# A change to a kernel

A Trainium2 kernel in Tile for eight cores. Each change is traced through the code before it is run; then its result is given, and at the end why.

## The inputs

From the reference program:

~~~python
D_MODEL = 1024
BATCH = 1
SEQ = 512
DEPTH = 1
MIX_WIDTH = D_MODEL
HEAD_DIM = 64
A_WIDTH = D_MODEL // 4
B_WIDTH = D_MODEL // 2
C_WIDTH = D_MODEL // 4
A_HEADS = A_WIDTH // HEAD_DIM
B_HEADS = B_WIDTH // HEAD_DIM
C_GROUPS = C_WIDTH // HEAD_DIM
IN_COLS = 2 * A_WIDTH + 3 * B_WIDTH + 2 * C_WIDTH
CHUNK = 128
MOBA_BLOCK = 256
MOBA_TOPK = 3
Q_BLK = 64
CONV_WIDTH = 31
MEM_LEN = 256
X_HEADS = 4
X_HEAD_DIM = D_MODEL // X_HEADS
D_FF = 4 * D_MODEL
EPS = 1e-6
kernel_name = "hymba_style_gmlp_moba_conformer_hybrid"
_drawn_inputs = setup_float32
def setup_float32(seed: int = 0) -> dict:
    key = jax.random.key(0)
    ks = jax.random.split(key, 24)
    f32 = jnp.float32
    L = DEPTH
    def nrm(k, shape, scale):
        return jax.random.normal(k, shape, f32) * scale
    def gain(k, shape):
        return 1.0 + 0.05 * jax.random.normal(k, shape, f32)
    return {
        "x": nrm(ks[0], (BATCH, SEQ, D_MODEL), 1.0),
        "mem": nrm(ks[1], (BATCH, MEM_LEN, D_MODEL), 1.0),
        "pre_mix_g": gain(ks[2], (L, D_MODEL)),
        "w_in": nrm(ks[3], (L, D_MODEL, IN_COLS), D_MODEL ** -0.5),
        "gate_ln_g": gain(ks[4], (L, A_WIDTH)),
        "gate_ln_b": nrm(ks[5], (L, A_WIDTH), 0.02),
        "w_s": nrm(ks[6], (L, A_HEADS, CHUNK, CHUNK), CHUNK ** -0.5),
        "b_s": nrm(ks[7], (L, A_HEADS, CHUNK), 0.02),
        "w_dw": nrm(ks[8], (L, CONV_WIDTH, C_WIDTH), CONV_WIDTH ** -0.5),
        "b_dw": nrm(ks[9], (L, C_WIDTH), 0.02),
        "conv_gn_g": gain(ks[10], (L, C_WIDTH)),
        "conv_gn_b": nrm(ks[11], (L, C_WIDTH), 0.02),
        "w_out": nrm(ks[12], (L, MIX_WIDTH, D_MODEL), MIX_WIDTH ** -0.5),
        "post_mix_g": gain(ks[13], (L, D_MODEL)),
        "pre_x_g": gain(ks[14], (L, D_MODEL)),
        "mem_g": gain(ks[15], (L, D_MODEL)),
        "w_xq": nrm(ks[16], (L, D_MODEL, D_MODEL), D_MODEL ** -0.5),
        "w_xkv": nrm(ks[17], (L, D_MODEL, 2 * D_MODEL), D_MODEL ** -0.5),
        "w_xo": nrm(ks[18], (L, D_MODEL, D_MODEL), D_MODEL ** -0.5),
        "post_x_g": gain(ks[19], (L, D_MODEL)),
        "pre_ffn_g": gain(ks[20], (L, D_MODEL)),
        "w_ff1": nrm(ks[21], (L, D_MODEL, D_FF), D_MODEL ** -0.5),
        "w_ff2": nrm(ks[22], (L, D_FF, D_MODEL), D_FF ** -0.5),
        "post_ffn_g": gain(ks[23], (L, D_MODEL)),
    }
def setup_float32(seed=0):
    import zlib
    import numpy as np
    out = dict(_drawn_inputs(seed))
    spreads = {}
    factors = {'gate_ln_g': 3.277, 'gate_ln_b': 6.839, 'b_s': 5.301, 'b_dw': 2.715, 'conv_gn_b': 5.599}
    for name, (base, spread) in spreads.items():
        noise = np.random.default_rng([zlib.crc32(name.encode()), seed]).standard_normal(out[name].shape)
        drawn = base * np.exp(spread * noise) if base else spread * noise
        out[name] = __import__('jax').numpy.asarray(drawn.astype(out[name].dtype))
    for name, factor in factors.items():
        out[name] = (out[name] * factor).astype(out[name].dtype)
    return out
def setup_inputs():
    return {k: jnp.asarray(v).astype(jnp.bfloat16) for k, v in setup_float32(0).items()}
~~~

## The kernel

This version passes the check below.

~~~python
import numpy as np
import ml_dtypes
from concourse import bass, mybir
AXES = ("core_a", "core_b", "hbm")
G8 = [list(range(8))]
NEG = -1.0e30
EPS = 1e-6
def input_shard_spec():
    return {
        "w_xkv": (None, None, AXES),
        "w_ff1": (None, None, AXES),
        "w_ff2": (None, AXES, None),
    }
def _consts():
    bf = ml_dtypes.bfloat16
    i = np.arange(128)
    eye = np.eye(128)
    mask_q = np.where(i[None, :] <= i[:, None], 0.0, NEG)
    mask_k = np.where(i[:, None] <= i[None, :], 0.0, NEG)
    ones = np.ones((128, 128))
    blk64 = (i[:, None] // 64 == i[None, :] // 64) / 64.0
    blk8 = (i[:, None] // 8 == i[None, :] // 8) / 1024.0
    tril = (i[:, None] <= i[None, :]).astype(np.float64)
    sel = np.zeros((128, 128))
    for m in range(128):
        sel[32 + m % 8, m] = 1.0
    sele = np.zeros((128, 128))
    for m in range(16):
        sele[2 * m, m] = 0.5
    for m in range(3):
        sele[32 + m, 16 + m] = 1.0
    cen = np.eye(64) - 1.0 / 64
    ca = np.concatenate([eye, ones], axis=1).astype(bf)
    cb = np.concatenate([mask_q, mask_k, blk64, blk8, tril, sel], axis=1).astype(bf)
    kaug = np.zeros((8, 2, 512))
    perm = np.zeros((8, 128, 128))
    t = np.arange(512)
    for h in range(8):
        slope8 = 8.0 * 2.0 ** -(h + 1)
        kaug[h, 0] = slope8 * 256 * (t // 256)
        kaug[h, 1] = slope8 * (t % 256)
        par = h % 2
        for m in range(64):
            src = m if par == 0 else (m + 32) % 64
            perm[h, [src, 64 + src], 64 + m] = 1.0
            perm[h, [src, 64 + src], 0:64] = cen[m]
    return ca, cb, kaug.astype(bf), perm.astype(bf), sele[:, 0:32].astype(bf)
def kernel(tc, ins, outs):
    nc = tc.nc
    bf = mybir.dt.bfloat16
    f32 = mybir.dt.float32
    AL = mybir.AluOpType
    AF = mybir.ActivationFunctionType
    ET = mybir.EngineType
    X = mybir.AxisListType.X
    V, S, T, P, Y = nc.vector, nc.scalar, nc.tensor, nc.gpsimd, nc.sync
    ds = bass.ds
    ca_np, cb_np, kaug_np, perm_np, sele_np = _consts()
    c_ca = nc.inline_tensor(ca_np, name="c_ca")
    c_cb = nc.inline_tensor(cb_np, name="c_cb")
    c_kaug = nc.inline_tensor(kaug_np, name="c_kaug")
    c_perm = nc.inline_tensor(perm_np, name="c_perm")
    c_sele = nc.inline_tensor(sele_np, name="c_sele")
    x_d = ins["x"][0]
    w_in = ins["w_in"][0].rearrange("(k p) c -> p k c", p=128)
    def gate(later, earlier):
        tc.add_manual_dep(later.ins, earlier.ins.name,
                          mybir.DependencyInfo(mybir.DependencyClass.Sync, mybir.DependencyReason.DATA), reason="load order")
    with tc.sbuf_pool(name="sb", bufs=1) as sb, tc.sbuf_pool(name="wk", bufs=2) as wk, \
            tc.psum_pool(name="ps", bufs=1) as ps:
        def t(shape, dt, name):
            return sb.tile(shape, dt, name=name)
        def bank(name, shape=None):
            return ps.tile(shape or [128, 512], f32, tag="p", bufs=7, name=name)
        bsa = t([128, 8, 24], f32, "bsa")
        yall = t([128, 8, 64], bf, "yall")
        mT = t([128, 256, 8], bf, "mT")
        kv = t([128, 8, 512], bf, "kv")
        pieces = [(0, 1), (1, 3), (3, 8)]
        x2a = [t([128, 8, b - a, 64], bf, f"x2a{a}") for a, b in pieces]
        part = [t([128, 8, 128], bf, f"part{c}") for c in range(4)]
        oa = [t([128, 1024], bf, f"oa{c}") for c in range(3)] + [t([64, 1024], bf, f"oa{c}") for c in (3, 4)]
        landing = [bsa, mT, yall, kv, *x2a, *part, *oa]
        with tc.manual_schedule(engines={ET.PE, ET.Activation, ET.DVE, ET.SP, ET.Pool}), \
                tc.collective(replica_groups=G8, shared_outs=[b[:] for b in landing], sems=len(landing)) as cc:
            def exchange(dst, dst_ap, src_ap, **kw):
                j = next(n for n, b in enumerate(landing) if b is dst)
                inc = cc.remote_dma_broadcast_einops(dst_ap, src_ap, remote_sem=cc.sems[j], **kw)
                cc.wait_inc(cc.sems[j], inc, acquire=[dst[:]])
            ca = t([128, 2, 128], bf, "ca")
            eye, ones = ca[:, 0, :], ca[:, 1, :]
            xt = [t([128, 1024], bf, f"x{i}") for i in range(4)]
            vecs = t([128, 128], bf, "vecs")
            cvec = t([128, 128], bf, "cvec")
            warm = t([128, 512], bf, "warm")
            V.memset(warm[:], 0.0)
            V.memset(cvec[:], 0.0)
            V.memset(vecs[:], 0.0)
            y2 = t([128, 544], bf, "y2")
            V.memset(y2[:], 0.0)
            vaug = t([128, 4, 128], bf, "vaug")
            V.memset(vaug[:], 1.0)
            wcb = t([128, 2], bf, "wcb")
            V.memset(wcb[:], 0.0)
            mean_m = t([128, 128], bf, "mean_m")
            V.memset(mean_m[:], 2.0 ** -10)
            S.dma_start(out=ca[:].rearrange("p a b -> p (a b)"), in_=c_ca[:, :])
            for i in (1, 3):
                S.dma_start(out=xt[i][:], in_=x_d[128 * i:128 * i + 128, :])
            S.preload_act_table_set("natural_log_exp_and_others")
            vec0 = t([8, 128], bf, "vec0")
            Y.dma_start(out=xt[0][:], in_=x_d[0:128, :])
            Y.dma_start(out=vec0[:], in_=ins["pre_mix_g"][0].rearrange("(k p) -> k p", p=128))
            Y.dma_start(out=xt[2][:], in_=x_d[256:384, :])
            pid = nc.sync.partition_id()
            grp = pid // 2
            wva = t([128, 8, 128], bf, "wva")
            Y.dma_start(out=wva[:, :, 0:64], in_=w_in[:, :, ds(pid * 64 + 1536, 64)])
            Y.dma_start(out=wva[:, :, 64:96], in_=w_in[:, :, ds(pid * 32 + 256, 32)])
            Y.dma_start(out=wva[:, :, 96:128], in_=w_in[:, :, ds(pid * 32, 32)])
            wag = t([128, 8, 128], bf, "wag")
            Y.dma_start(out=wag[:, :, 0:64], in_=w_in[:, :, ds(grp * 64 + 2048, 64)])
            Y.dma_start(out=wag[:, :, 64:128], in_=w_in[:, :, ds(grp * 64 + 2304, 64)])
            memo = t([32, 1024], bf, "memo")
            Y.dma_start(out=memo[:], in_=ins["mem"][0][ds(pid * 32, 32), :])
            wqk = t([128, 8, 128], bf, "wqk")
            Y.dma_start(out=wqk[:, :, 0:64], in_=w_in[:, :, ds(pid * 64 + 512, 64)])
            Y.dma_start(out=wqk[:, :, 64:128], in_=w_in[:, :, ds(pid * 64 + 1024, 64)])
            cb = t([128, 6, 128], bf, "cb")
            mask_q, mask_k, blk64, blk8, tril, sel = [cb[:, j, :] for j in range(6)]
            sele = t([128, 32], bf, "sele")
            Y.dma_start(out=cb[:].rearrange("p a b -> p (a b)"), in_=c_cb[:, :])
            qT = t([66, 512], bf, "qT")
            kT = t([66, 512], bf, "kT")
            V.memset(qT[64:66, :], 1.0)
            Y.dma_start(out=kT[64:66, :], in_=c_kaug[ds(pid, 1), :, :].rearrange("a p t -> (a p) t"))
            wkv = t([128, 8, 256], bf, "wkv")
            Y.dma_start(out=wkv[:], in_=ins["w_xkv"][0].rearrange("(k p) c -> p k c", p=128))
            bs = t([1, 128], bf, "bs")
            Y.dma_start(out=bs[:], in_=ins["b_s"][0][ds(grp, 1), :])
            lng = t([128, 32], bf, "lng")
            lnb = t([128, 32], bf, "lnb")
            Y.dma_start(out=lng[:], in_=ins["gate_ln_g"][0:1, ds(pid * 32, 32)].broadcast_to([128, 32]))
            Y.dma_start(out=lnb[:], in_=ins["gate_ln_b"][0:1, ds(pid * 32, 32)].broadcast_to([128, 32]))
            gmr = t([32, 1024], bf, "gmr")
            Y.dma_start(out=gmr[:], in_=ins["mem_g"][0:1, :].broadcast_to([32, 1024]))
            xown = t([64, 1024], bf, "xown")
            Y.dma_start(out=xown[:], in_=x_d[ds(pid * 64, 64), :])
            qid = P.partition_id()
            qgrp = qid // 2
            perm = t([128, 128], bf, "perm")
            P.dma_start(out=cvec[0:31, 0:64], in_=ins["w_dw"][0][:, ds(qgrp * 64, 64)])
            P.dma_start(out=cvec[0:30, 64:128], in_=ins["w_dw"][0][1:31, ds(qgrp * 64, 64)])
            for n, name in enumerate(["b_dw", "conv_gn_g", "conv_gn_b"]):
                P.dma_start(out=cvec[32 + n:33 + n, 0:64], in_=ins[name][0:1, ds(qgrp * 64, 64)])
            P.dma_start(out=perm[:], in_=c_perm[ds(qid, 1), :, :].rearrange("a p t -> (a p) t"))
            P.dma_start(out=sele[:], in_=c_sele[:, :])
            ws = t([128, 128], bf, "ws")
            P.dma_start(out=ws[:], in_=ins["w_s"][0][ds(qgrp, 1), :, :].rearrange("a p t -> (a p) t"))
            wms = [ps.tile([128, 512], f32, tag="w", bufs=1, name="wm")]
            def heat(n):
                for _ in range(n):
                    T.matmul(wms[-1][:], lhsT=warm[:, 0:128], rhs=warm[:], start=True, stop=True)
            heat(8)
            hT = t([128, 8, 512], bf, "hT")
            ss = [t([128, 2], f32, f"ss{i}") for i in range(2)]
            dgr = [t([128, 128], bf, f"dgr{i}") for i in range(4)]
            gmix = t([128, 8], f32, "gmix")
            gp0 = bank("gp0", [128, 8])
            T.matmul(gp0[:], lhsT=vec0[:], rhs=eye[0:8, 0:8], start=True, stop=True)
            heat(3)
            def x_stat(i):
                junk = wk.tile([128, 1024], bf, name="junk")
                acc = ss[i // 2][:, i % 2:i % 2 + 1]
                if i % 2 == 0:
                    V.scalar_tensor_tensor(junk[:], xt[i][:], 2.0 ** -10, xt[i][:], op0=AL.mult, op1=AL.mult, accum_out=acc)
                else:
                    S.activation(junk[:], xt[i][:], AF.Square, scale=1.0 / 32, accum_out=acc)
            def x_rstd(j):
                S.activation(ss[j][:], ss[j][:], AF.Ln, bias=EPS)
                S.activation(ss[j][:], ss[j][:], AF.Exp, scale=-0.5)
                for i in range(2):
                    V.tensor_scalar(dgr[2 * j + i][:], eye, ss[j][:, i:i + 1], None, op0=AL.mult)
            tr = {}
            def x_tr(i):
                pa, pb = bank("tr0"), bank("tr1")
                for k in range(8):
                    T.matmul((pa if k < 4 else pb)[:, 128 * (k % 4):128 * (k % 4) + 128], lhsT=xt[i][:, 128 * k:128 * k + 128],
                             rhs=dgr[i][:], start=(k % 4 == 0), stop=(k % 4 == 3), skip_group_check=True)
                tr[i] = pa, pb
            def x_out(i, h, by, ks=range(4)):
                c = slice(128 * i, 128 * i + 128)
                p = tr[i][h]
                if by is S:
                    for k in ks:
                        S.activation(hT[:, 4 * h + k, c], p[:, 128 * k:128 * k + 128], AF.Copy, scale=gmix[:, 4 * h + k:4 * h + k + 1])
                elif by is P:
                    S.activation(hT[:, 4 * h:4 * h + 4, c], p[:].rearrange("p (k t) -> p k t", k=4), AF.Copy)
                    P.tensor_tensor(hT[:, 4 * h:4 * h + 4, c], hT[:, 4 * h:4 * h + 4, c],
                                    gmix[:, 4 * h:4 * h + 4].unsqueeze(2).broadcast_to([128, 4, 128]), op=AL.mult)
                else:
                    lo, n = ks[0], len(ks)
                    by.tensor_tensor(hT[:, 4 * h + lo:4 * h + lo + n, c], p[:, 128 * lo:128 * (lo + n)].rearrange("p (k t) -> p k t", k=n),
                                     gmix[:, 4 * h + lo:4 * h + lo + n].unsqueeze(2).broadcast_to([128, n, 128]), op=AL.mult)
            vab = []
            def va_mm(i):
                if not vab:
                    vab.append(bank("va"))
                for k in range(8):
                    T.matmul(vab[0][:, 128 * i:128 * i + 128], lhsT=hT[:, k, 128 * i:128 * i + 128], rhs=wva[:, k, :],
                             start=(i == 0 and k == 0), stop=(i == 3 and k == 7), skip_group_check=True)
            ag = []
            th = t([64, 2, 256], f32, "th")
            def ag_mm(h):
                ag.append(bank("ag", [128, 256]))
                for k in range(8):
                    T.matmul(ag[h][:], lhsT=wag[:, k, :], rhs=hT[:, k, 256 * h:256 * h + 256], start=(k == 0), stop=(k == 7))
            def gated(h):
                c = 256 * h
                V.scalar_tensor_tensor(y2[0:64, 32 + c:288 + c], th[:, h, :], 1.0, ag[h][0:64, :], op0=AL.add, op1=AL.mult)
                V.tensor_copy(y2[64:128, 31 + c:287 + c], y2[0:64, 32 + c:288 + c])
            x_stat(0)
            x_stat(1)
            V.tensor_copy(gmix[:], gp0[:])
            x_rstd(0)
            x_stat(3)
            x_stat(2)
            x_tr(0)
            heat(1)
            x_tr(1)
            x_out(0, 1, P)
            x_out(0, 0, V)
            x_rstd(1)
            x_out(1, 1, P)
            heat(2)
            x_out(1, 0, V)
            x_tr(2)
            x_out(2, 1, S)
            x_out(2, 0, V)
            x_tr(3)
            x_out(3, 0, V)
            x_out(3, 1, V)
            S.preload_act_table_set("gelu_and_others")
            va_mm(0)
            va_mm(1)
            ag_mm(0)
            cps = bank("cps", [128, 32])
            T.matmul(cps[:, 0:32], lhsT=cvec[:], rhs=sele[:, 0:32], start=True, stop=True)
            wcol = t([128, 17], f32, "wcol")
            V.tensor_copy(wcol[:], cps[:, 0:17])
            V.tensor_copy(wcb[0:64, 0:2], cps[0:64, 17:19])
            for n, name in enumerate(["post_mix_g", "pre_x_g", "post_x_g", "pre_ffn_g", "post_ffn_g"]):
                P.dma_start(out=vecs[8 * n:8 * n + 8, :], in_=ins[name][0].rearrange("(k p) -> k p", p=128))
            cw = t([128, 17, 64], bf, "cw")
            P.tensor_tensor(cw[:], perm[:, 0:64].unsqueeze(1).broadcast_to([128, 17, 64]),
                            wcol[:].unsqueeze(2).broadcast_to([128, 17, 64]), op=AL.mult)
            ag_mm(1)
            va_mm(2)
            va_mm(3)
            va3 = vab[0][:].rearrange("p (i c) -> p i c", i=4)
            S.activation(th[:, 0, :], ag[0][64:128, :], AF.Tanh, scale=0.5)
            gated(0)
            S.activation(th[:, 1, :], ag[1][64:128, :], AF.Tanh, scale=0.5)
            gated(1)
            mss = t([32, 1], f32, "mss")
            mjunk = wk.tile([128, 1024], bf, name="junk")
            S.activation(mjunk[0:32, :], memo[:], AF.Square, scale=1.0 / 32, accum_out=mss[:])
            vu = t([128, 4, 64], bf, "vu")
            S.activation(vu[:], va3[:, :, 64:128], AF.Gelu)
            S.activation(vaug[:, :, 0:64], va3[:, :, 0:64], AF.Copy)
            S.preload_act_table_set("natural_log_exp_and_others")
            bst = t([128, 4, 6], f32, "bst")
            for i in range(4):
                last_bn = V.bn_stats(bst[:, i, :], vu[:, i, 0:32])
            exchange(bsa, bsa[:], bst[:].rearrange("p a b -> p (a b)"), repeat="R p f -> S p R f")
            P.tensor_tensor(gmr[:], memo[:], gmr[:], op=AL.mult)
            wo = t([128, 8, 1024], bf, "wo")
            w_out = ins["w_out"][0]
            wob = w_out[256:768, :].rearrange("(r p) c -> p r c", p=64)
            woa = w_out[0:256, :].rearrange("(r p) c -> p r c", p=32)
            woc = w_out[768:1024, :].rearrange("(r p) c -> p r c", p=32)
            def load_wo(h):
                rr = slice(4 * h, 4 * h + 4)
                return [Y.dma_start(out=dst, in_=src)
                        for dst, src in ((wo[0:64, rr], wob[:, rr]), (wo[64:96, rr], woa[:, rr]), (wo[96:128, rr], woc[:, rr]))]
            load_wo(0)
            Y.dma_start(out=wo[0:64, 4:8], in_=wob[:, 4:8])
            gate(Y.dma_start(out=wo[64:96, 4:8], in_=woa[:, 4:8]), last_bn)
            Y.dma_start(out=wo[96:128, 4:8], in_=woc[:, 4:8])
            wxq = t([128, 8, 1024], bf, "wxq")
            w_xq = ins["w_xq"][0].rearrange("(k p) c -> p k c", p=128)
            Y.dma_start(out=wxq[:, 0:1], in_=w_xq[:, 0:1])
            qp = []
            def qk_mm(h):
                qp.append([bank("qp", [128, 256]) for j in range(2)])
                for k in range(8):
                    for j in range(2):
                        T.matmul(qp[h][j][64 * j:64 * j + 64, :], lhsT=wqk[:, k, 64 * j:64 * j + 64], rhs=hT[:, k, 256 * h:256 * h + 256],
                                 start=(k == 0), stop=(k == 7), tile_position=(0, 64 * j))
            def qk_out(h):
                c = slice(256 * h, 256 * h + 256)
                V.tensor_copy(kT[0:64, c], qp[h][1][64:128, :])
                if h == 0:
                    V.tensor_copy(qT[0:64, c], qp[h][0][0:64, :])
                else:
                    S.activation(qT[0:64, c], qp[h][0][0:64, :], AF.Copy)
            yT = t([128, 512], bf, "yT")
            att = {}
            def att_s(i):
                c = slice(128 * i, 128 * i + 128)
                n = 128 * (i + 1)
                sp = bank("sp")
                T.matmul(sp[:, 0:n], lhsT=qT[:, c], rhs=kT[:, 0:n], start=True, stop=False, skip_group_check=True)
                T.matmul(sp[:, c], lhsT=eye, rhs=mask_q, start=False, stop=True, skip_group_check=True)
                mx = t([128, 1], f32, f"mx{i}")
                V.reduce_max(mx[:], sp[:, 0:n], axis=X)
                dg = t([128, 128], bf, f"dg{i}")
                V.tensor_scalar(dg[:], eye, mx[:], -1.0, op0=AL.mult, op1=AL.mult)
                att[i] = dg
            def att_t(i):
                c = slice(128 * i, 128 * i + 128)
                n = 128 * (i + 1)
                dg = att[i]
                tp = bank("tp")
                for j in range(i + 1):
                    T.matmul(tp[:, 128 * j:128 * j + 128], lhsT=kT[:, 128 * j:128 * j + 128], rhs=qT[:, c], start=(j == 0), stop=False,
                             skip_group_check=True)
                T.matmul(tp[:, c], lhsT=eye, rhs=mask_k, start=False, stop=False, skip_group_check=True)
                T.matmul(tp[:, 0:n].rearrange("p (j q) -> p j q", q=128), lhsT=ones, rhs=dg[:].unsqueeze(1).broadcast_to([128, i + 1, 128]),
                         start=False, stop=True, skip_group_check=True)
                pT = t([128, 512], bf, f"pT{i}")
                S.activation(pT[:, 0:n], tp[:, 0:n], AF.Exp, scale=0.125)
                att[i] = pT
            def att_v(i, out, first, last):
                pT = att[i]
                for j in range(i + 1):
                    T.matmul(out, lhsT=vaug[:, j, :], rhs=pT[:, 128 * j:128 * j + 128], start=(first and j == 0), stop=(last and j == i),
                             skip_group_check=True)
            cv = ps.tile([128, 256], f32, tag="w", bufs=1, name="cv")
            def conv(lo, hi):
                for m in range(lo, hi):
                    for hf in range(2):
                        T.matmul(cv[64 * hf:64 * hf + 64, :] if m < 16 else cv[64 * hf:64 * hf + 64, :].rearrange("p (a t) -> p a t", a=2),
                                 lhsT=cw[:, m, :], start=(m == 0), stop=(m == 16), tile_position=(0, 64 * hf),
                                 rhs=y2[:, 256 * hf + 2 * m + 2:256 * hf + 2 * m + 258] if m < 16 else
                                 ones.unsqueeze(1).broadcast_to([128, 2, 128]))
            qk_mm(0)
            qk_out(0)
            qk_mm(1)
            small = bank("small", [128, 16])
            for hf in range(2):
                T.matmul(small[64 * hf:64 * hf + 64, 0:2], lhsT=perm[:, 64:128], rhs=wcb[:], start=True, stop=True,
                         tile_position=(0, 64 * hf), skip_group_check=True)
            gnc = t([128, 2], f32, "gnc")
            V.tensor_copy(gnc[:], small[:, 0:2])
            qk_out(1)
            conv(0, 6)
            S.activation(mss[:], mss[:], AF.Ln, bias=EPS)
            S.activation(mss[:], mss[:], AF.Exp, scale=-0.5)
            dm = t([32, 32], bf, "dm")
            V.tensor_scalar(dm[:], eye[0:32, 0:32], mss[:], None, op0=AL.mult)
            att_s(0)
            att_s(1)
            mp = bank("mp", [128, 8, 32])
            for k in range(8):
                T.matmul(mp[:, k, :], lhsT=gmr[:, 128 * k:128 * k + 128], rhs=dm[:], start=(k == 0), stop=(k == 7), skip_group_check=True)
            mo = t([128, 32, 8], bf, "mo")
            last_m = S.activation(mo[:].rearrange("p t k -> p k t"), mp[:], AF.Copy)
            exchange(mT, mT[:].rearrange("p (r t) k -> p r (t k)", r=8), mo[:].rearrange("p t k -> p (t k)"), repeat="R p f -> S p R f")
            for a, b in ((1, 3), (3, 5), (5, 6)):
                gate(Y.dma_start(out=wxq[:, a:b], in_=w_xq[:, a:b]), last_m)
            conv(6, 10)
            mv = t([128, 4, 2], f32, "mv")
            bsa4 = bsa[:].rearrange("p r (i s) -> p i r s", i=4)
            for n in range(4):
                V.bn_aggr(mv[:, n, :], bsa4[:, n])
            rsa = t([128, 4], f32, "rsa")
            S.activation(rsa[:], mv[:, :, 1], AF.Ln, bias=EPS)
            S.activation(rsa[:], rsa[:], AF.Exp, scale=-0.5)
            utp = bank("utp", [32, 512])
            for i in range(4):
                T.matmul(utp[:, 128 * i:128 * i + 128], lhsT=vu[:, i, 32:64], rhs=eye, start=(i == 0), stop=(i == 3), skip_group_check=True)
            uT = t([32, 512], f32, "uT")
            S.activation(uT[:], utp[:], AF.Copy)
            att_s(2)
            att_s(3)
            conv(10, 17)
            sqc = t([128, 256], bf, "sqc")
            S.activation(sqc[:], cv[:], AF.Square)
            att_t(0)
            att_t(1)
            wps = bank("wps", [128, 128])
            T.matmul(wps[:], lhsT=ws[:], rhs=eye, start=True, stop=True)
            wsT = t([128, 128], bf, "wsT")
            vr = bank("vr", [128, 256])
            T.matmul(vr[:], lhsT=blk64, rhs=sqc[:], start=True, stop=True)
            rsc = t([128, 256], f32, "rsc")
            S.activation(rsc[:], vr[:], AF.Ln, bias=EPS)
            S.activation(rsc[:], rsc[:], AF.Exp, scale=-0.5)
            vl = t([128, 4, 32], f32, "vl")
            V.tensor_tensor(vl[:], vu[:, :, 0:32], mv[:, :, 0:1].broadcast_to([128, 4, 32]), op=AL.subtract)
            V.tensor_tensor(vl[:], vl[:], rsa[:].unsqueeze(2).broadcast_to([128, 4, 32]), op=AL.mult)
            vlb = t([128, 4, 32], bf, "vlb")
            P.tensor_tensor(vl[:], vl[:], lng[:].unsqueeze(1).broadcast_to([128, 4, 32]), op=AL.mult)
            P.tensor_tensor(vlb[:], vl[:], lnb[:].unsqueeze(1).broadcast_to([128, 4, 32]), op=AL.add)
            V.tensor_tensor(wsT[:], wps[:], tril, op=AL.mult)
            xc = t([128, 256], f32, "xc")
            V.scalar_tensor_tensor(xc[:], cv[:], gnc[:, 0:1], rsc[:], op0=AL.mult, op1=AL.mult)
            zc = t([128, 256], f32, "zc")
            V.tensor_scalar(zc[:], xc[:], gnc[:, 1:2], -40.0, op0=AL.add, op1=AL.max)
            att_t(2)
            op3 = [bank("op", [128, 384])]
            for i in range(2):
                att_v(i, op3[0][:, 128 * i:128 * i + 128], i == 0, False)
            att_t(3)
            mxp = bank("mxp", [32, 512])
            T.matmul(mxp[:].rearrange("p (i t) -> p i t", i=4), lhsT=ones[0:1, 0:32], rhs=bs[:].unsqueeze(1).broadcast_to([1, 4, 128]),
                     start=True, stop=False, skip_group_check=True)
            for i in range(4):
                T.matmul(mxp[:, 128 * i:128 * i + 128], lhsT=vlb[:, i, :], rhs=wsT[:], start=False, stop=(i == 3), skip_group_check=True)
            att_v(2, op3[0][:, 256:384], False, True)
            op3.append(bank("op", [128, 128]))
            att_v(3, op3[1][:], True, True)
            S.activation(zc[:], zc[:], AF.Exp, scale=-1.0)
            S.activation(zc[:], zc[:], AF.Ln, bias=1.0)
            S.activation(zc[:], zc[:], AF.Exp, scale=-1.0)
            lr012 = t([64, 384], f32, "lr012")
            S.activation(lr012[:], op3[0][64:128, :], AF.Ln)
            S.activation(lr012[:], lr012[:], AF.Exp, scale=-1.0)
            lr3 = t([64, 128], f32, "lr3")
            S.activation(lr3[:], op3[1][64:128, :], AF.Ln)
            S.activation(lr3[:], lr3[:], AF.Exp, scale=-1.0)
            V.tensor_tensor(yT[64:96, :], mxp[:], uT[:], op=AL.mult)
            V.scalar_tensor_tensor(yT[96:128, 0:256], xc[0:32, :], gnc[0:32, 1:2], zc[0:32, :], op0=AL.add, op1=AL.mult)
            V.scalar_tensor_tensor(yT[96:128, 256:512], xc[64:96, :], gnc[64:96, 1:2], zc[64:96, :], op0=AL.add, op1=AL.mult)
            kvs = t([128, 512], bf, "kvs")
            zp = [bank("zp", [128, 256]) for j in range(2)]
            for j in range(2):
                for k in range(8):
                    T.matmul(zp[j][:], lhsT=wkv[:, k, 128 * j:128 * j + 128], rhs=mT[:, :, k], start=(k == 0), stop=(k == 7))
            gps = bank("gps", [128, 64])
            T.matmul(gps[:], lhsT=vecs[:], rhs=eye[:, 0:64], start=True, stop=True)
            g3p = bank("g3p", [128, 128])
            T.matmul(g3p[:], lhsT=sel, rhs=vecs[:], start=True, stop=True)
            xop = bank("xop", [128, 8, 64])
            for k in range(8):
                T.matmul(xop[:, k, :], lhsT=xown[:, 128 * k:128 * k + 128], rhs=eye[0:64, 0:64],
                         start=(k == 0), stop=(k == 7), skip_group_check=True)
            late_y = V.tensor_tensor(yT[0:64, 0:384], op3[0][0:64, :], lr012[:], op=AL.mult)
            last_y = V.tensor_tensor(yT[0:64, 384:512], op3[1][0:64, :], lr3[:], op=AL.mult)
            wms.append(ps.tile([128, 512], f32, tag="w", bufs=1, name="wm"))
            exchange(yall, yall[:], yT[:], rearrange="R p (S t) -> S p R t")
            V.tensor_copy(kvs[:, 0:256], zp[0][:])
            last_kv = S.activation(kvs[:, 256:512], zp[1][:], AF.Copy)
            exchange(kv, kv[:], kvs[:], repeat="R p f -> S p R f")
            wxo = t([128, 8, 1024], bf, "wxo")
            w_xo = ins["w_xo"][0].rearrange("(k p) c -> p k c", p=128)
            gate(Y.dma_start(out=wxq[:, 6:8], in_=w_xq[:, 6:8]), last_kv)
            gc = t([128, 64], f32, "gc")
            V.tensor_copy(gc[:], gps[:])
            g_pm, g_px, g_pox, g_pf = [gc[:, 8 * n:8 * n + 8] for n in range(4)]
            g3 = t([128, 128], f32, "g3")
            V.tensor_copy(g3[:], g3p[:])
            g2f = t([128, 8], f32, "g2f")
            V.tensor_tensor(g2f[:], g_pox, g_pf, op=AL.mult)
            def b8(col, n=64):
                return col.unsqueeze(2).broadcast_to([128, 8, n])
            xo = t([128, 8, 64], bf, "xo")
            S.activation(xo[:], xop[:], AF.Copy)
            for h in range(2):
                for q in range(2):
                    ch = (slice(None), slice(4 * q, 4 * q + 4), slice(512 * h, 512 * h + 512))
                    Y.dma_start(out=wxo[ch], in_=w_xo[ch])
            wf1 = t([128, 8, 512], bf, "wf1")
            Y.dma_start(out=wf1[:], in_=ins["w_ff1"][0].rearrange("(k p) c -> p k c", p=128))
            wf2 = t([128, 4, 1024], bf, "wf2")
            for k in range(6):
                if k < 4:
                    V.tensor_scalar(wxq[:, k, :], wxq[:, k, :], g_px[:, k:k + 1], None, op0=AL.mult)
                else:
                    S.activation(wxq[:, k, :], wxq[:, k, :], AF.Copy, scale=g_px[:, k:k + 1])
            def proj(w, rhs, name, order, between=None):
                yps = [bank(name, [128, 4, 64]) for h in range(2)]
                for n, (h, rs) in enumerate(order):
                    if between is not None and n == 1:
                        between()
                    for r in rs:
                        for m in range(4):
                            T.matmul(yps[h][:, m, :], lhsT=w[:, r, 512 * h + 128 * m:512 * h + 128 * m + 128], rhs=rhs(r),
                                     start=(r == 0 and m == 0), stop=(r == 7 and m == 3), skip_group_check=True)
                return yps
            def b4(col, h):
                return col[:, 4 * h:4 * h + 4].unsqueeze(2).broadcast_to([128, 4, 64])
            def post_norm(yps, gcomb, xgres, og, done, fill, gpost, cuts):
                sq = wk.tile([128, 8, 64], bf, name="sq")
                t1 = [wk.tile([128, 4, 64], bf, name=f"t1{h}") for h in range(2)]
                t2 = None if gpost is None else wk.tile([128, 8, 64], bf, name="t2")
                for h in range(2):
                    S.activation(sq[:, 4 * h:4 * h + 4], yps[h][:], AF.Square)
                    V.tensor_tensor(t1[h][:], yps[h][:], b4(gcomb, h), op=AL.mult)
                fill(0)
                if gpost is not None:
                    V.tensor_tensor(t2[:, 0:4], yps[0][:], b4(gpost, 0), op=AL.mult)
                sp_ = bank("ssp", [128, 64])
                for k in range(8):
                    T.matmul(sp_[:], lhsT=mean_m, rhs=sq[:, k, :], start=(k == 0), stop=(k == 7))
                r = wk.tile([128, 64], f32, name="r")
                S.activation(r[:], sp_[:], AF.Ln, bias=EPS)
                rb = wk.tile([128, 64], bf, name="rb")
                S.activation(rb[:], r[:], AF.Exp, scale=-0.5)
                for n, (a, b) in enumerate(cuts):
                    for h in range(2):
                        lo, hi = max(a, 4 * h), min(b, 4 * h + 4)
                        if lo < hi:
                            tt = t1[h][:, lo - 4 * h:hi - 4 * h]
                            V.tensor_tensor(tt, tt, rb[:].unsqueeze(1).broadcast_to([128, hi - lo, 64]), op=AL.mult)
                            made = V.tensor_tensor(og[n][:, lo - a:hi - a], tt, xgres[:, lo:hi], op=AL.add)
                    done(n, made)
                fill(1)
                if gpost is not None:
                    for k in range(4, 8):
                        S.activation(t2[:, k, :], yps[1][:, k - 4, :], AF.Copy, scale=gpost[:, k:k + 1])
                return rb, t2
            def plain_norm(t2, rb, xres, name):
                oo = t([128, 8, 64], bf, name)
                V.tensor_tensor(t2[:], t2[:], rb[:].unsqueeze(1).broadcast_to([128, 8, 64]), op=AL.mult)
                V.tensor_tensor(oo[:], t2[:], xres, op=AL.add)
                return oo
            def v_tr(h):
                vtp = bank("vtp")
                for mc in range(2):
                    for half in range(2):
                        c = 256 * mc + 128 * half
                        T.matmul(vtp[:, c:c + 128], lhsT=kv[:, 4 + h, 256 * half + 128 * mc:256 * half + 128 * mc + 128], rhs=eye,
                                 start=(c == 0), stop=(c == 384), skip_group_check=True)
                S.activation(xt[h][:, 0:512], vtp[:], AF.Copy)
            halves = [(h, range(8)) for h in range(2)]
            x1 = t([128, 8, 64], bf, "x1r")
            x1s = t([128, 2, 64], bf, "x1s")
            sq1 = t([128, 8, 64], bf, "sq1")
            def have_x1(n, made):
                if n == 1:
                    V.tensor_tensor(x1s[:], x1[:, 6:8], g_px[:, 6:8].unsqueeze(2).broadcast_to([128, 2, 64]), op=AL.mult)
                S.activation(sq1[:, 4 * n:4 * n + 4], x1[:, 4 * n:4 * n + 4], AF.Square)
                v_tr(n)
            yp = proj(wo, lambda r: yall[:, r, :], "yp", halves)
            post_norm(yp, g_pm, xo, [x1[:, 0:4], x1[:, 4:8]], have_x1, lambda n: heat(2) if n == 0 else None, None, [(0, 4), (4, 8)])
            rx = t([128, 64], f32, "rx")
            def row_scale():
                s1p = bank("s1p", [128, 64])
                for k in range(8):
                    T.matmul(s1p[:], lhsT=mean_m, rhs=sq1[:, k, :], start=(k == 0), stop=(k == 7))
                S.activation(rx[:], s1p[:], AF.Ln, bias=EPS)
                S.activation(rx[:], rx[:], AF.Exp, scale=-0.5, bias=-float(np.log(16.0)))
            qp2 = proj(wxq, lambda r: x1[:, r, :] if r < 6 else x1s[:, r - 6, :], "qp2", halves, row_scale)
            q2 = [t([128, 4, 64], bf, f"q2{h}") for h in range(2)]
            mx2 = [t([128, 1], f32, f"mx2{h}") for h in range(2)]
            dg2 = [t([128, 128], bf, f"dg2{h}") for h in range(2)]
            pt2 = [t([128, 2, 128], bf, f"pt2{h}") for h in range(2)]
            o2 = [t([128, 4, 64], bf, f"o2{h}") for h in range(2)]
            rcs = rsc[:].rearrange("p (h q) -> p h q", h=2)
            xs, tps = [], []
            for hh in range(2):
                V.tensor_tensor(q2[hh][:], qp2[hh][:], rx[:].unsqueeze(1).broadcast_to([128, 4, 64]), op=AL.mult)
            v_tr(2)
            v_tr(3)
            for hh in range(2):
                xs.append(bank("xs", [128, 256]))
                for half in range(2):
                    for hp in range(2):
                        T.matmul(xs[hh][64 * hp:64 * hp + 64, :], lhsT=q2[hh][:, 2 * hp + half, :],
                                 rhs=kv[:, 2 * hh + hp, 256 * half:256 * half + 256],
                                 start=(half == 0), stop=(half == 1), tile_position=(0, 64 * hp), skip_group_check=True)
                V.reduce_max(mx2[hh][:], xs[hh][:], axis=X)
                V.tensor_scalar(dg2[hh][:], eye, mx2[hh][:], -1.0, op0=AL.mult, op1=AL.mult)
                tps.append(bank("tps", [128, 2, 128]))
                for mc in range(2):
                    for hp in range(2):
                        for half in range(2):
                            c = 256 * half + 128 * mc
                            T.matmul(tps[hh][:, mc, 64 * hp:64 * hp + 64], lhsT=kv[:, 2 * hh + hp, c:c + 128], rhs=q2[hh][:, 2 * hp + half, :],
                                     start=(mc == 0 and hp == 0 and half == 0), stop=False, skip_group_check=True)
            for hh in range(2):
                T.matmul(tps[hh][:], lhsT=ones, rhs=dg2[hh][:].unsqueeze(1).broadcast_to([128, 2, 128]),
                         start=False, stop=True, skip_group_check=True)
                S.activation(pt2[hh][:], tps[hh][:], AF.Exp)
            for hh in range(2):
                rcp = bank("rcp", [128, 128])
                for mc in range(2):
                    T.matmul(rcp[:], lhsT=ones, rhs=pt2[hh][:, mc, :], start=(mc == 0), stop=(mc == 1))
                ovp = bank("ovp", [128, 4, 64])
                for hp in range(2):
                    for half in range(2):
                        for mc in range(2):
                            T.matmul(ovp[:, 2 * hp + half, :], lhsT=xt[2 * hh + hp][:, 256 * mc + 128 * half:256 * mc + 128 * half + 128],
                                     rhs=pt2[hh][:, mc, 64 * hp:64 * hp + 64],
                                     start=(hp == 0 and half == 0 and mc == 0), stop=(hp == 1 and half == 1 and mc == 1), skip_group_check=True)
                V.reciprocal(rcs[:, hh], rcp[:])
                V.tensor_tensor(o2[hh][:].rearrange("p (a b) q -> p a b q", a=2), ovp[:].rearrange("p (a b) q -> p a b q", a=2),
                                rcs[:, hh].rearrange("p (a q) -> p a q", a=2).unsqueeze(2).broadcast_to([128, 2, 2, 64]), op=AL.mult)
            x1f = t([128, 8, 64], bf, "x1f")
            P.tensor_tensor(x1f[:], x1[:], b8(g_pf), op=AL.mult)
            yp2 = proj(wxo, lambda r: o2[r // 4][:, r % 4, :], "yp2", [(h, range(4 * q, 4 * q + 4)) for q in range(2) for h in range(2)])
            last_x2 = []
            x2g = [t([128, b - a, 64], bf, f"x2g{a}") for a, b in pieces]
            def send_x2(n, made):
                last_x2.append(made)
                exchange(x2a[n], x2a[n][:].rearrange("p r k t -> p r (k t)"), x2g[n][:].rearrange("p k t -> p (k t)"),
                         repeat="R p f -> S p R f")
            rb2, t2x = post_norm(yp2, g2f[:], x1f, x2g, send_x2, lambda n: heat(2) if n == 0 else heat(8), g_pox, pieces)
            gate(Y.dma_start(out=wf2[:], in_=ins["w_ff2"][0].rearrange("(k p) c -> p k c", p=128)), last_x2[-1])
            x2 = plain_norm(t2x, rb2, x1[:], "x2r")
            x2f = t([128, 4, 128], f32, "x2f")
            ms2b = t([128, 4], bf, "ms2b")
            def own_rows():
                x2t = t([128, 512], bf, "x2t")
                S.activation(x2t[:].rearrange("p (t g) -> p g t", g=8), x2[:], AF.Copy)
                x2p = bank("x2p", [128, 4, 128])
                for c in range(4):
                    T.matmul(x2p[:, c, :], lhsT=x2t[:, 128 * c:128 * c + 128], rhs=eye,
                             start=(c == 0), stop=(c == 3), skip_group_check=True)
                V.tensor_copy(x2f[:], x2p[:])
                ms2 = t([128, 4], f32, "ms2")
                for c in range(4):
                    j2 = wk.tile([128, 128], bf, name="j2")
                    S.activation(j2[:], x2f[:, c, :], AF.Square, accum_out=ms2[:, c:c + 1])
                V.tensor_copy(ms2b[:], ms2[:])
            f1 = t([128, 4, 512], bf, "f1")
            fp = [bank("fp") for m in range(4)]
            for n, (a, b) in enumerate(pieces):
                for m in range(4):
                    for k in range(a, b):
                        T.matmul(fp[m][:].rearrange("p (r t) -> p r t", r=8), lhsT=wf1[:, k, 128 * m:128 * m + 128],
                                 rhs=x2a[n][:, :, k - a, :], start=(k == 0), stop=(k == 7))
                if n == 1:
                    own_rows()
            msp = bank("msp", [128, 4])
            T.matmul(msp[:], lhsT=blk8, rhs=ms2b[:], start=True, stop=True)
            e2 = t([128, 4], f32, "e2")
            for m in range(4):
                rl = wk.tile([128, 512], bf, name="rl")
                S.activation(rl[:], fp[m][:], AF.Relu)
                rv = rl[:].rearrange("p (r c t) -> p r c t", r=8, c=4)
                V.tensor_tensor(f1[:, m, :].rearrange("p (c r t) -> p r c t", c=4, r=8), rv, rv, op=AL.mult)
            V.tensor_scalar(e2[:], msp[:], EPS, None, op0=AL.add)
            V.tensor_tensor(e2[:], e2[:], e2[:], op=AL.mult)
            V.tensor_scalar(e2[:], e2[:], EPS, None, op0=AL.mult)
            f2p, fins = {}, {}
            def ff2(c):
                f2p[c] = [bank("f2p") for nh in range(2)]
                for m in range(4):
                    for nh in range(2):
                        T.matmul(f2p[c][nh][:], lhsT=f1[:, m, 128 * c:128 * c + 128], rhs=wf2[:, m, 512 * nh:512 * nh + 512],
                                 start=(m == 0), stop=(m == 3))
            def send_part(c, pc):
                exchange(part[c], part[c][:], pc[:].rearrange("p (g e) -> p g e", g=8), rearrange="R (S t) g e -> S (t g) R e")
            def ff2_out(c):
                pc = wk.tile([128, 1024], bf, name="pc")
                V.tensor_copy(pc[:, 0:512], f2p[c][0][:])
                S.activation(pc[:, 512:1024], f2p[c][1][:], AF.Copy)
                send_part(c, pc)
            def ff2_strip(c, lo, n):
                fb = bank("f2p", [128, n])
                for m in range(4):
                    T.matmul(fb[:], lhsT=f1[:, m, 128 * c:128 * c + 128], rhs=wf2[:, m, lo:lo + n], start=(m == 0), stop=(m == 3))
                return fb
            def fin_sum(c):
                if c == 0:
                    pair = [b[:].rearrange("p (r e) -> p r e", r=2) for b in (xc, zc)]
                    for n in range(2):
                        V.tensor_tensor(pair[n], part[c][:, 4 * n:4 * n + 2], part[c][:, 4 * n + 2:4 * n + 4], op=AL.add)
                    V.tensor_tensor(pair[0], pair[0], pair[1], op=AL.add)
                    fs = rsc[:, 128 * c:128 * c + 128]
                    V.tensor_tensor(fs, xc[:, 0:128], xc[:, 128:256], op=AL.add)
                else:
                    fs = bank("fs", [128, 128])
                    for r in range(8):
                        T.matmul(fs[:], lhsT=eye, rhs=part[c][:, r, :], start=(r == 0), stop=(r == 7))
                j3 = wk.tile([128, 128], bf, name="j2")
                fsb = t([128, 1], bf, f"fsb{c}")
                with nc.allow_low_precision(reason="rounded once, as the operand of the next product"):
                    S.activation(j3[:], fs if c == 0 else fs[:], AF.Square, accum_out=fsb[:])
                fg = t([128, 128], f32, f"fg{c}")
                V.tensor_tensor(fg[:], fs if c == 0 else fs[:], g3[:], op=AL.mult)
                fins[c] = fsb, fg
            def fin(c):
                fsb, fg = fins[c]
                fm = bank("fm", [128, 2])
                T.matmul(fm[:, 0:1], lhsT=blk8, rhs=fsb[:], start=True, stop=True)
                fr = wk.tile([128, 1], f32, name="fr")
                S.activation(fr[:], fm[:, 0:1], AF.Ln, bias=e2[:, c:c + 1])
                S.activation(fr[:], fr[:], AF.Exp, scale=-0.5)
                fo = wk.tile([128, 128], bf, name="fo")
                last = V.scalar_tensor_tensor(fo[:], fg[:], fr[:], x2f[:, c, :], op0=AL.mult, op1=AL.add)
                for n, buf in enumerate(oa[c:c + 1] if c < 3 else oa[3:5]):
                    tt = 16 if c < 3 else 8
                    exchange(buf, buf[:].rearrange("p (g e) -> p g e", g=8), fo[8 * tt * n:8 * tt * n + 8 * tt, :],
                             repeat="R (t g) e -> S (R t) g e", sizes={"t": tt, "g": 8})
                return last
            def store(c):
                o = outs[0][0].rearrange("(r c t) d -> c r t d", r=8, c=4)
                if c < 3:
                    return [Y.dma_start(out=o[c], in_=oa[c][:])]
                return [Y.dma_start(out=o[3, :, 8 * n:8 * n + 8], in_=oa[3 + n][:]) for n in range(2)]
            ff2(0)
            ff2_out(0)
            ff2(1)
            ff2_out(1)
            fin_sum(0)
            ff2(2)
            ff2_out(2)
            fin(0)
            pc3 = wk.tile([128, 1024], bf, name="pc")
            fa = ff2_strip(3, 0, 512)
            V.tensor_copy(pc3[:, 0:512], fa[:])
            fb = ff2_strip(3, 512, 256)
            S.activation(pc3[:, 512:768], fb[:], AF.Copy)
            fc = ff2_strip(3, 768, 256)
            last_pc = V.tensor_copy(pc3[:, 768:1024], fc[:])
            send_part(3, pc3)
            gate(store(0)[0], last_pc)
            fin_sum(1)
            fin(1)
            fin_sum(2)
            fin(2)
            fin_sum(3)
            last_o = fin(3)
            gate(store(1)[0], last_o)
            store(2)
            store(3)
~~~

## The check

Each version is built for the chip and then run in the instruction-level simulator with its race detector on. The run must end, and the outputs must be finite and agree with the reference within bounds. A version can fail by a data race, a semaphore race, a deadlock, NaN or inf, wrong values, a read of memory that it has not written, or a refusal by the build. The simulator fills memory that was never written with NaN and refuses most reads of bytes that still belong to an earlier tile. Tile gives a tile its slot at its first write; tiles of one tag take their slots in the order in which the code first writes them, while other ready work may be reordered; a deadlock over slots is found when the kernel is built.

## Change 1, to the kernel above

~~~diff
--- before.py
+++ after.py
@@ -526,6 +526,7 @@
                 V.tensor_tensor(t2[:], t2[:], rb[:].unsqueeze(1).broadcast_to([128, 8, 64]), op=AL.mult)
                 V.tensor_tensor(oo[:], t2[:], xres, op=AL.add)
                 return oo
+            vtps = []
             def v_tr(h):
                 vtp = bank("vtp")
                 for mc in range(2):
@@ -533,7 +534,9 @@
                         c = 256 * mc + 128 * half
                         T.matmul(vtp[:, c:c + 128], lhsT=kv[:, 4 + h, 256 * half + 128 * mc:256 * half + 128 * mc + 128], rhs=eye,
                                  start=(c == 0), stop=(c == 384), skip_group_check=True)
-                S.activation(xt[h][:, 0:512], vtp[:], AF.Copy)
+                vtps.append(vtp)
+            def v_out(h):
+                S.activation(xt[h][:, 0:512], vtps[h][:], AF.Copy)
             halves = [(h, range(8)) for h in range(2)]
             x1 = t([128, 8, 64], bf, "x1r")
             x1s = t([128, 2, 64], bf, "x1s")
@@ -542,9 +545,9 @@
                 if n == 1:
                     V.tensor_tensor(x1s[:], x1[:, 6:8], g_px[:, 6:8].unsqueeze(2).broadcast_to([128, 2, 64]), op=AL.mult)
                 S.activation(sq1[:, 4 * n:4 * n + 4], x1[:, 4 * n:4 * n + 4], AF.Square)
-                v_tr(n)
             yp = proj(wo, lambda r: yall[:, r, :], "yp", halves)
-            post_norm(yp, g_pm, xo, [x1[:, 0:4], x1[:, 4:8]], have_x1, lambda n: heat(2) if n == 0 else None, None, [(0, 4), (4, 8)])
+            post_norm(yp, g_pm, xo, [x1[:, 0:4], x1[:, 4:8]], have_x1, lambda n: heat(2) if n == 0 else [v_tr(h) for h in range(4)], None, [(0, 4), (4, 8)])
+            v_out(0)
             rx = t([128, 64], f32, "rx")
             def row_scale():
                 s1p = bank("s1p", [128, 64])
@@ -558,12 +561,14 @@
             dg2 = [t([128, 128], bf, f"dg2{h}") for h in range(2)]
             pt2 = [t([128, 2, 128], bf, f"pt2{h}") for h in range(2)]
             o2 = [t([128, 4, 64], bf, f"o2{h}") for h in range(2)]
-            rcs = rsc[:].rearrange("p (h q) -> p h q", h=2)
+            sm2 = [t([128, 1], f32, f"sm2{h}") for h in range(2)]
+            dgs = [t([128, 128], bf, f"dgs{h}") for h in range(2)]
             xs, tps = [], []
             for hh in range(2):
                 V.tensor_tensor(q2[hh][:], qp2[hh][:], rx[:].unsqueeze(1).broadcast_to([128, 4, 64]), op=AL.mult)
-            v_tr(2)
-            v_tr(3)
+            v_out(1)
+            v_out(2)
+            v_out(3)
             for hh in range(2):
                 xs.append(bank("xs", [128, 256]))
                 for half in range(2):
@@ -571,8 +576,7 @@
                         T.matmul(xs[hh][64 * hp:64 * hp + 64, :], lhsT=q2[hh][:, 2 * hp + half, :],
                                  rhs=kv[:, 2 * hh + hp, 256 * half:256 * half + 256],
                                  start=(half == 0), stop=(half == 1), tile_position=(0, 64 * hp), skip_group_check=True)
-                V.reduce_max(mx2[hh][:], xs[hh][:], axis=X)
-                V.tensor_scalar(dg2[hh][:], eye, mx2[hh][:], -1.0, op0=AL.mult, op1=AL.mult)
+                V.reduce_max(mx2[hh][:], xs[hh][:], axis=X, negate=True)
                 tps.append(bank("tps", [128, 2, 128]))
                 for mc in range(2):
                     for hp in range(2):
@@ -581,13 +585,18 @@
                             T.matmul(tps[hh][:, mc, 64 * hp:64 * hp + 64], lhsT=kv[:, 2 * hh + hp, c:c + 128], rhs=q2[hh][:, 2 * hp + half, :],
                                      start=(mc == 0 and hp == 0 and half == 0), stop=False, skip_group_check=True)
             for hh in range(2):
+                V.tensor_scalar(dg2[hh][:], eye, mx2[hh][:], None, op0=AL.mult)
+            for hh in range(2):
                 T.matmul(tps[hh][:], lhsT=ones, rhs=dg2[hh][:].unsqueeze(1).broadcast_to([128, 2, 128]),
                          start=False, stop=True, skip_group_check=True)
+                junk = wk.tile([128, 1024], bf, name="junk")
+                S.activation(junk[:, 0:256], xs[hh][:], AF.Exp, bias=mx2[hh][:], accum_out=sm2[hh][:])
                 S.activation(pt2[hh][:], tps[hh][:], AF.Exp)
+                V.reciprocal(sm2[hh][:], sm2[hh][:])
+                V.tensor_scalar(dgs[hh][:], eye, sm2[hh][:], None, op0=AL.mult)
             for hh in range(2):
                 rcp = bank("rcp", [128, 128])
-                for mc in range(2):
-                    T.matmul(rcp[:], lhsT=ones, rhs=pt2[hh][:, mc, :], start=(mc == 0), stop=(mc == 1))
+                T.matmul(rcp[:], lhsT=ones, rhs=dgs[hh][:], start=True, stop=True)
                 ovp = bank("ovp", [128, 4, 64])
                 for hp in range(2):
                     for half in range(2):
@@ -595,9 +604,8 @@
                             T.matmul(ovp[:, 2 * hp + half, :], lhsT=xt[2 * hh + hp][:, 256 * mc + 128 * half:256 * mc + 128 * half + 128],
                                      rhs=pt2[hh][:, mc, 64 * hp:64 * hp + 64],
                                      start=(hp == 0 and half == 0 and mc == 0), stop=(hp == 1 and half == 1 and mc == 1), skip_group_check=True)
-                V.reciprocal(rcs[:, hh], rcp[:])
                 V.tensor_tensor(o2[hh][:].rearrange("p (a b) q -> p a b q", a=2), ovp[:].rearrange("p (a b) q -> p a b q", a=2),
-                                rcs[:, hh].rearrange("p (a q) -> p a q", a=2).unsqueeze(2).broadcast_to([128, 2, 2, 64]), op=AL.mult)
+                                rcp[:].rearrange("p (a q) -> p a q", a=2).unsqueeze(2).broadcast_to([128, 2, 2, 64]), op=AL.mult)
             x1f = t([128, 8, 64], bf, "x1f")
             P.tensor_tensor(x1f[:], x1[:], b8(g_pf), op=AL.mult)
             yp2 = proj(wxo, lambda r: o2[r // 4][:, r % 4, :], "yp2", [(h, range(4 * q, 4 * q + 4)) for q in range(2) for h in range(2)])
~~~

### Trace

1. The hunks in order.
   - Hunks 1 and 2 add the list `vtps` and split `v_tr(h)`. The four matmuls into a `vtp` bank (tag "p") stay, and the ScalarE copy to `xt[h][:, 0:512]` moves to `v_out(h)`.
   - Hunk 3 drops `v_tr(n)` from `have_x1`. All four `v_tr` calls go to `fill(1)` of the first `post_norm`, and `v_out(0)` follows it.
   - Hunk 4 drops `rcs`, adds `sm2` (two `[128, 1]` f32) and `dgs` (two `[128, 128]` bf16), and replaces `v_tr(2)`, `v_tr(3)` by `v_out(1)` to `v_out(3)`.
   - Hunk 5 gives `reduce_max` the flag `negate=True` and removes the `dg2` write from that loop.
   - Hunk 6 writes `dg2` in its own loop, and adds a `junk` tile, an Exp of `xs[hh]` with `accum_out=sm2`, a reciprocal and `dgs`.
   - Hunk 7 makes `rcp` a single matmul of `ones` and `dgs`.
   - Hunk 8 removes the reciprocal into `rcs` and lets the `o2` product read `rcp[:]`.

2. Can four held `vtp` banks use up the seven of tag "p"? First writes run: `yp`0, `yp`1, `ssp`, `vtp`0 to `vtp`3. That makes seven, if nothing has been released. The next is `qp2`0. The readers of `yp`0 are the Square and the `t1` product, both issued before `fill(0)`; with `gpost` None there are no others. So `yp`0 and `yp`1 free without any help from later PE work, and `ssp` frees after the Ln. `qp2`0, `s1p` and `qp2`1 fit in those three.

3. Then `xs`0, `tps`0, `xs`1, `tps`1 are needed. `vtp`0 frees at `v_out(0)`, whose only producers are PE matmuls already ahead in the queue. `s1p` frees at the Ln of `rx`, and `qp2`0 and `qp2`1 free at the two `q2` products. `v_out(1)` to `v_out(3)` wait only on earlier PE work. Seven banks are free by then and four are taken. `rcp`0 and `ovp`0 raise that to at most six. `rcp`1 and `ovp`1 can take the `xs` and `tps` banks, which end at Exp reads that precede these matmuls in the dependence chain. No cycle appears.

4. Does `v_tr` still read `kv` after its landing? The line `cc.wait_inc(cc.sems[j], inc, acquire=[dst[:]])` for `kv` is traced in the `exchange(kv, ...)` call, well before `post_norm`. The four `v_tr` calls come later in trace order, so their reads depend on the acquire. The sending of `kvs` does not depend on `v_tr` on any core, so no cross-core circle exists.

5. Are the `xt[h]` bytes written before the `ovp` matmuls read them? `v_out(0)` to `v_out(3)` all precede the `ovp` loop and write columns 0 to 511. The read takes `256 * mc + 128 * half` plus 128, at most 512. The `vtps` indices 0 to 3 match the list comprehension's order.

6. Softmax signs: `mx2` should now hold −max, so `dg2 = eye * mx2` has −max on the diagonal, where the earlier code multiplied by −1. `tps` adds ones times `dg2`, which is −max per query column. The ScalarE formula is func(scale·in + bias), so `bias=mx2` gives exp(s − max). `sm2` is a row sum over 256 keys for row 64·hp + q. Both agree in layout with column 64·hp + q of `tps`.

7. Is the new sum consistent in value? `pt2` subtracts the bf16 rounding of max, while `sm2` uses the f32 max. Scores are near unit spread, so the maximum lies around 3, where the bf16 step is 2^-6 and the error is at most 0.008. That gives a factor within 0.8 percent. `dgs` adds a bf16 rounding of up to 0.4 percent. These are of the order of the other bf16 roundings, and `yp2` is normalised afterwards, so wrong values from this alone are unlikely.

8. `sm2` is fresh, but `accum_out` writes it before `V.reciprocal` reads it. `ss` is likewise never cleared before its `accum_out`. `junk` has no reader, and its width 256 lies inside 1024. `xs[hh]` is read by VectorE and then by ScalarE; the second needs `mx2`, the first one's output, so the two reads of that bank are ordered.

9. `rcp`: ones transposed times diag(1/sum) puts 1/sum of query column c in every partition, over columns 0 to 127. With `start=True, stop=True` the whole used area is written. `rcs` has no remaining reader, and `rsc` keeps its own tile for `fin_sum(0)`. SBUF growth is about half a KiB per partition, so the sum is skipped.

10. Are the operands of the final product legal? The line is `V.tensor_tensor(o2[hh]..., ovp[:]..., rcp[:].rearrange("p (a q) -> p a q", a=2).unsqueeze(2).broadcast_to([128, 2, 2, 64]), op=AL.mult)`. `ovp = bank("ovp", [128, 4, 64])` and `rcp = bank("rcp", [128, 128])` both come from `ps.tile`, so both tensor inputs lie in PSUM. Before the change the second was `rcs[:, hh]`, a view of the SBUF tile `rsc` filled by `V.reciprocal(rcs[:, hh], rcp[:])`.

11. The Trainium skill's PSUM page states that a VectorE instruction may take at most one tensor input from PSUM, and that a second one is read as zeros with no error on the chip. The exception for pointer scalars does not apply: `rcp` enters as a `[128, 2, 2, 64]` tensor. Elsewhere this kernel brings one side to SBUF first: `uT` is copied from `utp` before `mxp * uT`, `g3` from `g3p`, and `gnc` from `small`.

12. What follows on each path? If the build or its operand check enforces the rule, the kernel is refused. If it does not and the zeros are modelled, `o2` is 0 for both halves, so `yp2` is 0, the cross-attention branch adds nothing, `x2` equals `x1`, and every output is finite but wrong. The Ln with `bias=EPS` keeps that path free of NaN.

13. Weighing: slots, acquire order, layouts and rounding all close. The single fault is the two-PSUM-input product, present on every schedule and met when the instruction is built. The likeliest first report is a refusal by the build; wrong values come second. A pass remains only if neither build nor simulator holds the rule, which the printed lines do not settle.

Verdict before the run: the build refuses it (chance of passing: 20 in 100).

### Result

The version was refused by the build.

~~~text
AssertionError: tensor_tensor: in0 and in1 cannot both be in PSUM; an instruction reads at most one non-scalar input from PSUM (copy one to SBUF first)
~~~

## Trying a fix

Steps 10 and 11 found this fault: in the `o2` `tensor_tensor`, the message's in0 is the `ovp` view and in1 the `rcp` view, both PSUM banks. A repair must copy `rcp` to SBUF; the free `rsc` storage holds both halves, and `dgs` stays.

~~~diff
--- before.py
+++ after.py
@@ -562,4 +562,5 @@
             pt2 = [t([128, 2, 128], bf, f"pt2{h}") for h in range(2)]
             o2 = [t([128, 4, 64], bf, f"o2{h}") for h in range(2)]
+            rcs = rsc[:].rearrange("p (h q) -> p h q", h=2)
             sm2 = [t([128, 1], f32, f"sm2{h}") for h in range(2)]
             dgs = [t([128, 128], bf, f"dgs{h}") for h in range(2)]
@@ -598,4 +599,5 @@
                 rcp = bank("rcp", [128, 128])
                 T.matmul(rcp[:], lhsT=ones, rhs=dgs[hh][:], start=True, stop=True)
+                V.tensor_copy(rcs[:, hh], rcp[:])
                 ovp = bank("ovp", [128, 4, 64])
                 for hp in range(2):
@@ -606,5 +608,5 @@
                                      start=(hp == 0 and half == 0 and mc == 0), stop=(hp == 1 and half == 1 and mc == 1), skip_group_check=True)
                 V.tensor_tensor(o2[hh][:].rearrange("p (a b) q -> p a b q", a=2), ovp[:].rearrange("p (a b) q -> p a b q", a=2),
-                                rcp[:].rearrange("p (a q) -> p a q", a=2).unsqueeze(2).broadcast_to([128, 2, 2, 64]), op=AL.mult)
+                                rcs[:, hh].rearrange("p (a q) -> p a q", a=2).unsqueeze(2).broadcast_to([128, 2, 2, 64]), op=AL.mult)
             x1f = t([128, 8, 64], bf, "x1f")
             P.tensor_tensor(x1f[:], x1[:], b8(g_pf), op=AL.mult)
~~~

The product now reads `ovp` from PSUM and `rcs` from SBUF. No tile is added; `rsc` was last read for `xc` and is next written in `fin_sum(0)`. The copy waits only on the `rcp` matmul, so the seven banks still turn over. What remains is a fault that the refusal hid, such as the held `vtp` banks or the bf16 rounding of 1/sum; both look harmless, so a pass is likely. Chance of passing: 86 in 100.

The patched version passed the check.

The run confirms that an SBUF second operand lets the build go through and that the rest of change 1, the four held `vtp` banks and the `sm2` sums included, stays within the bounds; it was not run on a chip. The patch cures the fault for the check. Copying `rcp` was one choice and not a necessity, as the try has it: the message asks for either input in SBUF, so a copy of `ovp` would also meet the rule. The patch gives up only the direct read of `rcp`, for one VectorE copy per half. The printed code shows no second place to mend.

## Why change 1 failed

The rule that decides the case is the limit of one non-scalar PSUM input per `tensor_tensor`, set by the build and given for VectorE on the Trainium skill's PSUM page. Before the change, `V.reciprocal(rcs[:, hh], rcp[:])` kept to it: the same instruction that inverted the sum also moved it to SBUF. Change 1 put the reciprocal ahead of the matmul, on `sm2`, and nothing took over the move.

On a chip. The build refuses this version, so no program exists and nothing reaches a chip.

The trace in hindsight. The verdict was right, by the real cause. Step 10 decided it by following both operands to `ps.tile`, and step 11 supplied the rule.

Step 1 miscounts the hunks: the diff has seven, with the single `rcp` matmul in the sixth and the `o2` product in the seventh. Nothing later rests on that.

In step 11 `gnc` does not illustrate the rule: it enters its instructions as a pointer scalar, which the rule does not count. The tensor inputs beside it in the product for `xc` are `cv` in PSUM and `rsc` in SBUF.

Step 7 takes the scores to be near unit spread, and they are not printed; its error of 0.008 is right for a maximum between 2 and 4.

Step 12 left open whether the build enforces the rule; the result settles that it does. The patched version keeps the four held `vtp` banks and the bf16 `dgs`, and it passed. That agrees with steps 2 and 3, which found no cycle over the seven banks, and with step 7, which expected the rounding to stay harmless.

To carry over. When a change removes an operation that also carried a PSUM result into SBUF, trace each tensor input of the VectorE instruction that consumed it back to its pool. Such an instruction may take at most one tensor input from PSUM, pointer scalars not counted, and the build refuses a `tensor_tensor` with two.
